# A change to a kernel

A Trainium2 kernel in Tile. Each change is traced through the code before it is run; then its result is given, and at the end why.

## The inputs

From the reference program:

~~~python
D_MODEL = 1024
BATCH = 1
SEQ = 1024
DEPTH = 1
N_META = 16
GRID_W = 64
EXPAND = 2
D_MIX = EXPAND * D_MODEL
GLA_WIDTH = D_MIX // 2
GLA_HEADS = 4
GLA_DV = GLA_WIDTH // GLA_HEADS
GLA_DK = GLA_DV // 2
GLA_KEY_WIDTH = GLA_HEADS * GLA_DK
GLA_GATE_RANK = 16
GLA_TAU = 16.0
GLA_CHUNK = 64
NA_WIDTH = D_MIX - GLA_WIDTH
NA_HEAD_DIM = 64
NA_HEADS = NA_WIDTH // NA_HEAD_DIM
NA_WIN_H_MAX = 8
NA_WIN_W = 16
RMS_EPS = 1e-6
IN_SPLIT_WIDTHS = (GLA_KEY_WIDTH, GLA_KEY_WIDTH, GLA_WIDTH, GLA_GATE_RANK, GLA_GATE_RANK, GLA_WIDTH,
                   NA_WIDTH, NA_WIDTH, NA_WIDTH, NA_WIDTH)
D_IN_PROJ = sum(IN_SPLIT_WIDTHS)
kernel_name = "hybrid_gla_natten_meta_encoder"
_drawn_inputs = setup_inputs
def setup_inputs(seed: int = 0) -> dict:
    key = jax.random.key(seed)
    ks = jax.random.split(key, 16)
    f32 = jnp.float32
    nrm = lambda k, s, sc: jax.random.normal(k, s, f32) * sc
    return {
        "x": nrm(ks[0], (BATCH, SEQ, D_MODEL), 1.0),
        "meta_tokens": nrm(ks[1], (N_META, D_MODEL), 1.0),
        "norm_g": 1.0 + nrm(ks[2], (DEPTH, D_MODEL), 0.02),
        "w_in": nrm(ks[3], (DEPTH, D_MODEL, D_IN_PROJ), D_MODEL ** -0.5),
        "w_decay_fwd": nrm(ks[4], (DEPTH, GLA_GATE_RANK, GLA_KEY_WIDTH), GLA_GATE_RANK ** -0.5),
        "b_decay_fwd": nrm(ks[5], (DEPTH, GLA_KEY_WIDTH), 0.1),
        "w_decay_bwd": nrm(ks[6], (DEPTH, GLA_GATE_RANK, GLA_KEY_WIDTH), GLA_GATE_RANK ** -0.5),
        "b_decay_bwd": nrm(ks[7], (DEPTH, GLA_KEY_WIDTH), 0.1),
        "gla_out_norm_g": 1.0 + nrm(ks[8], (DEPTH, GLA_DV), 0.02),
        "q_norm_g": 1.0 + nrm(ks[9], (DEPTH, NA_HEAD_DIM), 0.02),
        "k_norm_g": 1.0 + nrm(ks[10], (DEPTH, NA_HEAD_DIM), 0.02),
        "rpb": nrm(ks[11], (DEPTH, NA_HEADS, 2 * NA_WIN_H_MAX - 1, 2 * NA_WIN_W - 1), 0.02),
        "meta_bias": nrm(ks[12], (DEPTH, NA_HEADS, N_META), 0.02),
        "w_out": nrm(ks[13], (DEPTH, D_MIX, D_MODEL), D_MIX ** -0.5),
    }
def setup_inputs(seed=0):
    import zlib
    import numpy as np
    out = dict(_drawn_inputs(seed))
    spreads = {}
    factors = {'norm_g': 3.417,
     'b_decay_fwd': 4.758,
     'b_decay_bwd': 4.898,
     'gla_out_norm_g': 7.612,
     'q_norm_g': 8.0,
     'k_norm_g': 8.0,
     'rpb': 8.0,
     'meta_bias': 8.0}
    for name, (base, spread) in spreads.items():
        noise = np.random.default_rng([zlib.crc32(name.encode()), seed]).standard_normal(out[name].shape)
        drawn = base * np.exp(spread * noise) if base else spread * noise
        out[name] = __import__('jax').numpy.asarray(drawn.astype(out[name].dtype))
    for name, factor in factors.items():
        out[name] = (out[name] * factor).astype(out[name].dtype)
    return out
~~~

## The kernel

This version passes the check below. Parts that the changes do not touch are left out, as marked.

~~~python
import heapq
from contextlib import ExitStack
import concourse.bass as bass
import concourse.tile as tile
from concourse import mybir
from concourse._compat import with_exitstack
F32 = mybir.dt.float32
F32R = mybir.dt.float32r
U32 = mybir.dt.uint32
AF = mybir.ActivationFunctionType
OP = mybir.AluOpType
AX = mybir.AxisListType
# ... lines 13 to 16 left out
NKB = 8
# ... lines 18 to 22 left out
class Sched:
    def __init__(self):
        self.pe = 0.0
        self.heap = []
# ... lines 27 to 33 stand in the diff
            if not state:
                state.append(1)
                fn()
        self.n += 1
        heapq.heappush(self.heap, (self.pe + ns, self.n, once))
        return once
    def adv(self, ns):
        self.pe += ns
        while self.heap and self.heap[0][0] <= self.pe:
            heapq.heappop(self.heap)[2]()
    def flush(self):
        while self.heap:
            heapq.heappop(self.heap)[2]()
    def step_filler(self):
        if self.filler is None:
            return False
        try:
            c = next(self.filler)
        except StopIteration:
# ... lines 53 to 83 stand in the diff
    tc: tile.TileContext,
    x: bass.AP,
    xp: bass.AP,
    meta: bass.AP,
# ... lines 88 to 105 left out
):
    nc = tc.nc
    pe, dve, act, pool, sp = nc.tensor, nc.vector, nc.scalar, nc.gpsimd, nc.sync
    S = Sched()
    ctx.enter_context(tc.manual_schedule())
    def f32(ap):
        return ap.bitcast(F32)
    psum = ctx.enter_context(tc.tile_pool(name="psum", bufs=2, space=PSUM))
    dram = ctx.enter_context(tc.tile_pool(name="dram", bufs=1, space=DRAM))
    con = ctx.enter_context(tc.tile_pool(name="con", bufs=1))
    wp = ctx.enter_context(tc.tile_pool(name="wp", bufs=NW))
    shr = ctx.enter_context(tc.tile_pool(name="shr", bufs=4))
    upool_cm = tc.tile_pool(name="upool", bufs=1, side="right")
# ... lines 119 to 121 left out
    def ps_tile(tag, name, bufs):
        return psum.tile([128, 512], F32, tag=tag, name=name, bufs=bufs)
    ident = con.tile([128, 128], F32, name="ident")
# ... lines 125 to 133 left out
        pieces.extend((key, i, a) for i, a in enumerate(aps))
# ... lines 135 to 143 left out
    split = {}
# ... lines 145 to 151 left out
    def piece_split(j):
        if j < len(pieces):
            n = pieces[j][2].shape[1]
            wh = wp.tile([128, 512], F32R, tag="wh", name=f"wh{j}")
            wl = wp.tile([128, 512], F32R, tag="wl", name=f"wl{j}")
            r = raw.pop(j)
            if j % 2 == 0:
                act.activation(wh[:, :n], r[:, :n], AF.Copy)
                pool.tensor_tensor(wl[:, :n], r[:, :n], f32(wh[:, :n]), OP.subtract)
            else:
                dve.tensor_copy(wh[:, :n], r[:, :n])
                dve.tensor_tensor(wl[:, :n], r[:, :n], f32(wh[:, :n]), OP.subtract)
            split[(pieces[j][0], pieces[j][1])] = (wh, wl)
            piece_dma(j + NRAW)
    nsplit = [0]
    def pump():
        piece_split(nsplit[0])
        nsplit[0] += 1
    uh = upool.tile([128, NKB, 1024], F32R, name="uh")
    ul = upool.tile([128, NKB, 1024], F32R, name="ul")
    um = upool.tile([128, NKB, 48], F32R, name="um")
# ... lines 173 to 177 left out
    xt = {}
    def x_load(b, q):
        t = zt_tile(f"x{b}")
        if b == 8:
            q.dma_start(t[:16], meta)
        else:
            q.dma_start(t, xp[b])
        xt[b] = t
    sp.dma_start(gbc, normg)
    x_load(8, act)
    x_load(0, sp)
    for j in range(NRAW):
        piece_dma(j)
    act.dma_start(ident, c_ident)
    act.dma_start(qkg_t, qkg)
# ... lines 193 to 201 stand in the diff
        act.activation(j0[:n], t[:n, :512], AF.Square, accum_out=st[:n, 0:1])
        act.activation(j1[:n], t[:n, 512:], AF.Square, accum_out=st[:n, 1:2])
# ... lines 204 to 209 stand in the diff
                k = 4 * half + kk
                pe.transpose(pt[:, kk * n : kk * n + n], t[:n, k * 128 : k * 128 + 128], ident[:n, :n])
            src = pt[:, : 4 * n].rearrange("p (k n) -> p k n", k=4)
            ks = slice(4 * half, 4 * half + 4)
            if b == 8:
                act.activation(um[:, ks, 0:16], src, AF.Copy)
                dve.tensor_tensor(um[:, ks, 32:48], src, f32(um[:, ks, 0:16]), OP.subtract)
            else:
                cs = slice(b * 128, b * 128 + 128)
                act.activation(uh[:, ks, cs], src, AF.Copy)
                dve.tensor_tensor(ul[:, ks, cs], src, f32(uh[:, ks, cs]), OP.subtract)
        S.adv(900)
    def mm3(ps, ah, al, bh, bl, start, stop):
        pe.matmul(ps, ah, bh, start=start, stop=False)
        pe.matmul(ps, ah, bl, start=False, stop=False)
        pe.matmul(ps, al, bh, start=False, stop=stop)
    def natural(key, b, c0, c1, pump_last=False):
        ps = ps_tile("pd", f"pn_{key[0]}{key[1]}_{b}", 2)
        cs = slice(b * 128, b * 128 + 128)
        for k in range(NKB):
            while (key, k) not in split:
                pump()
            wh, wl = split[(key, k)]
            mm3(ps[:, : c1 - c0], uh[:, k, cs], ul[:, k, cs], wh[:, c0:c1], wl[:, c0:c1], k == 0, k == NKB - 1)
            if pump_last:
                pump()
            yield 3 * (c1 - c0) / 2.4
        return ps
    def transposed(key, half, c0, pump_last=False):
        ps = ps_tile("pd", f"pz_{key[0]}{key[1]}_{c0}_{half}", 2)
        ts = slice(half * 512, half * 512 + 512)
        for k in range(NKB):
            while (key, k) not in split:
                pump()
            wh, wl = split[(key, k)]
# ... lines 245 to 250 left out
    def meta_natural(key, c0, c1):
        ps = ps_tile("pd", f"pm_{key[0]}{key[1]}", 2)
        for k in range(NKB):
            while (key, k) not in split:
                pump()
            wh, wl = split[(key, k)]
# ... lines 257 to 270 left out
    nap = na_stack.enter_context(tc.tile_pool(name="nap", bufs=1))
# ... lines 272 to 278 left out
    def na_static():
        for a in range(2):
            pool.memset(f32(K1[a][:, 8, :]), 0.0)
            pool.memset(f32(K2[a][64 * a : 64 * a + 64, 8, :]), 0.0)
        pool.memset(V0, 0.0)
        pool.memset(f32(MB), 0.0)
        for b0, b1 in ((0, 5), (5, 9)):
            st = zt_tile(f"mask{b0}")
            n = (b1 - b0) * BLK
            for a in range(2):
                act.dma_start(st[64 * a : 64 * a + 64, :n], c_mask[:, b0 * BLK : b1 * BLK])
            sv = st[:, :n].rearrange("p (b t) -> p b t", t=BLK)
            dve.tensor_copy(K2[0][64:128, b0:b1], sv[64:128])
            dve.tensor_copy(K2[1][0:64, b0:b1], sv[0:64])
        ho = zt_tile("hot")
        for a in range(2):
            act.dma_start(ho[64 * a : 64 * a + 64, 0:512], c_hot)
        for e in range(2):
            es = slice(256 * e, 256 * e + 256)
            dve.tensor_copy(Q2[0][e][64:128], ho[64:128, es])
            dve.tensor_copy(Q2[1][e][0:64], ho[0:64, es])
        mb = zt_tile("mb")
        act.dma_start(mb[:, 0:576], mbias)
        mbv = mb[:, 0:576].rearrange("p (h m) -> p h m", h=16)
        for lo in (0, 64):
            dve.tensor_copy(MB[lo : lo + 16], mbv[lo : lo + 16])
        mh = shr.tile([128, 1024], F32R, tag="zt", name="mh", bufs=3)
        mhv = mh[:, 0:576].rearrange("p (h m) -> p h m", h=16)
        for lo in (32, 96):
            dve.tensor_copy(mhv[lo : lo + 32], mbv[lo : lo + 32])
            dve.tensor_tensor(MB[lo : lo + 32], mbv[lo : lo + 32], f32(mhv[lo : lo + 32]), OP.subtract)
    nat, vnat, kvm = {}, {}, {}
    def dense_na(p):
        key = ("na", p)
        vn = nap.tile([128, 8, 128], F32, tag="vnat", name=f"vnat{p}")
        vnat[p] = vn
        nat[p] = []
        def tile_evac(ps, b):
            sq = nap.tile([128, 256], F32, tag="sq", name=f"sq{p}_{b}", bufs=2)
            ss = nap.tile([128, 4], F32, tag="ss", name=f"ss{p}_{b}", bufs=2)
            act.activation(sq, ps[:, 0:256], AF.Square)
            act.activation(vn[:, b, :], ps[:, 256:384], AF.Copy)
            dve.tensor_reduce(ss, sq.rearrange("p (a d) -> p a d", a=4), AX.X, OP.add)
            rstd(ss, ss, 1.0 / 64, 4)
            def fin():
                qk = nap.tile([128, 256], F32, tag="nat", name=f"nat{p}_{b}", bufs=12)
                dve.tensor_tensor(
                    qk.rearrange("p (a d) -> p a d", a=4),
                    ps[:, 0:256].rearrange("p (a d) -> p a d", a=4),
                    ss[:, :, None].to_broadcast([128, 4, 64]),
                    OP.mult,
# ... lines 330 to 346 stand in the diff
        sm = nap.tile([16, 2], F32, tag="kvs", name=f"kvs{p}", bufs=1)
        act.activation(tmp, ps[32:48, 0:256], AF.Copy)
        dve.tensor_tensor(kv, ps[0:16, 0:256], tmp, OP.add)
        act.activation(tmp[:, 0:128], kv[:, 0:128], AF.Square)
        dve.tensor_reduce(sm, tmp[:, 0:128].rearrange("p (a d) -> p a d", a=2), AX.X, OP.add)
        rstd(sm, sm, 1.0 / 64, 2)
        def fin_m():
            dve.tensor_tensor(
                kv[:, 0:128].rearrange("p (a d) -> p a d", a=2),
                kv[:, 0:128].rearrange("p (a d) -> p a d", a=2),
                sm[:, :, None].to_broadcast([16, 2, 64]),
                OP.mult,
# ... lines 359 to 371 stand in the diff
        sp.dma_start(V0[0:32], vn[0:32])
        sp.dma_start(V0[36:92], vn[32:88])
        sp.dma_start(V1[4:100], vn[32:128])
        for g in range(4):
            for b in (g, g + 4):
                sp.dma_start(V0[32:36, b], kv[4 * g : 4 * g + 4, 128:256])
                sp.dma_start(V1[0:4, b], kv[4 * g : 4 * g + 4, 128:256])
        for b, g in ((2, 3), (7, 0)):
            sp.dma_start(V0[124:128, b], kv[4 * g : 4 * g + 4, 128:256])
            sp.dma_start(V1[100:104, b], kv[4 * g : 4 * g + 4, 128:256])
        pm = ps_tile("pt", f"kmt{p}", 1)
        pe.transpose(pm[:, 0:16], kv[:, 0:128], ident[:16, :16])
        dve.tensor_scalar(
            kmr[:, 0:32].rearrange("p (a m) -> p a m", a=2),
            pm[:, None, 0:16].to_broadcast([128, 2, 16]),
            gk_t, None, OP.mult,
        )
        dve.tensor_scalar(kmr[:, 32:36], pm[:, 0:4], gk_t, None, OP.mult)
        km = kmr.rearrange("p (b m) -> p b m", b=9)
        for a in range(2):
            r = slice(64 * a, 64 * a + 64)
            o = slice(64 - 64 * a, 128 - 64 * a)
            ms = slice(MSLOT, MSLOT + 4)
            dve.tensor_copy(K1[a][r, :, ms], km[r])
            dve.tensor_tensor(K2[a][r, :, ms], km[r], f32(K1[a][r, :, ms]), OP.subtract)
# ... lines 397 to 403 stand in the diff
            bs = slice(4 * hb, 4 * hb + 4)
            for a in range(2):
                r = slice(64 * a, 64 * a + 64)
                for d0, s0, n in ((0, 0, 32), (36, 32, 96)):
                    act.activation(K1[a][r, bs, d0 : d0 + n], src[r, :, s0 : s0 + n], AF.Copy, scale=gk_t[r])
                    dve.scalar_tensor_tensor(
                        K2[a][r, bs, d0 : d0 + n], src[r, :, s0 : s0 + n], gk_t[r],
                        f32(K1[a][r, bs, d0 : d0 + n]), OP.mult, OP.subtract,
                    )
                o = slice(64 - 64 * a, 128 - 64 * a)
# ... lines 414 to 421 stand in the diff
        for bb in range(2):
            pe.transpose(pt[:, bb * 128 : bb * 128 + 128], nat[p][2 * i + bb][:, 0:128], ident)
        src = pt[:, 0:256].rearrange("p (b r c) -> p b r c", b=2, r=16, c=8)
        def v(ap):
            return ap.rearrange("p (r b c) -> p b r c", r=16, b=2, c=8)
        for a in range(2):
# ... lines 428 to 430 left out
            q1 = nap.tile([128, 256], F32R, tag=f"Q1_{a}", name=f"Q1_{p}{a}{i}", bufs=2)
            act.activation(v(q2[r]), src[r], AF.Copy)
            dve.tensor_tensor(v(q1[o]), src[r], v(f32(q2[r])), OP.subtract)
            pool.tensor_scalar(q1[r], f32(q2[r]), 1.0, 0.0, OP.mult, OP.add)
            Q1[a] = (q1, q2)
    wt = {}
    def wt_load(head):
        if head < 16:
            t = nap.tile([128, 808], F32, tag="wt", name=f"wt{head}", bufs=3)
            sp.dma_start(t, wtab[head])
            wt[head] = t
    def chunks(i, R):
        w = 92 if R == 0 else 100
        if i in (0, 3):
            tail = 128 if R == 0 else 104
            return [(0, w), (w, w), (2 * w, tail)]
        return [(c * w, w) for c in range(4)]
    def qk(p, i, R, a):
        sb = START_BLOCK[i]
        w, k0 = (92, 0) if R == 0 else (100, 32)
        ps = ps_tile("ps", f"s{p}{i}{R}{a}", 2)
        q1, q2 = Q1[a]
        qs = slice(R * 128, R * 128 + 128)
        dst = ps[:, 0 : 4 * w].rearrange("p (b t) -> p b t", b=4)
# ... lines 455 to 475 stand in the diff
                off = (92 if i == 0 else 0) if R == 0 else 404 + (100 if i == 0 else 0)
                dve.tensor_tensor_reduce(
# ... lines 478 to 499 stand in the diff
                t = nap.tile([128, 512], F32, tag="PT", name=f"PT{p}{i}{R}{a}", bufs=3)
                w = ch[0][1]
                act.activation(t[:w, 0:256], pp[:w, 0:256], AF.Copy)
                w = ch[2][1]
                e = 128 * len(ch)
                dve.tensor_copy(t[:w, 256:e], pp[:w, 256:e])
                PT.append(t)
            return PT
        def pv(u, PT):
            i, R = u
            ch = chunks(i, R)
            if i % 2 == 0 and R == 0:
                po[0] = ps_tile("po", f"po{p}{i}", 1)
            u4 = (i % 2) * 2 + R
            V = V0 if R == 0 else V1
            for c, (c0, w) in enumerate(ch):
# ... lines 516 to 522 left out
            if u4 == 3:
# ... lines 524 to 526 left out
                dve.tensor_tensor(gv, po[0].rearrange("p (i r c) -> p i r c", i=2, r=16, c=16), gv, OP.mult)
                if i == 3:
                    sp.dma_start(o_scr[8 + p], g)
        for s in range(len(units) + 1):
            PT = None
            if prev is not None:
                PT = transposes(*prev)
                pu = prev[0]
                yield ("w", 107 * 2 * len(chunks(*pu)))
            if s < len(units):
                prev = (units[s], *softmax(units[s]))
                yield ("w", 620)
                i, R = units[s]
                if R == 1 and i < 3:
                    q_prep(p, i + 1)
# ... lines 542 to 554 stand in the diff
    G = {}
    def dense_gz(h):
        key = ("gz", h)
        q = zt_tile(f"gq{h}", gpool[0] if h % 2 else None)
        k = zt_tile(f"gk{h}", gpool[0] if h % 2 else None)
        for half in range(2):
            ps = yield from transposed(key, half, 0)
            act.activation(
                seq_view(q)[:, 4 * half : 4 * half + 4],
                ps.rearrange("p (b r c) -> p b r c", b=4, r=16, c=8), AF.Copy, scale=128.0 ** -0.5,
            )
        ps = ps_tile("pd", f"pkm{h}", 2)
        for kk in range(NKB):
            wh, wl = split[(key, kk)]
            pe.matmul(ps[:, 0:48], wh[:, 128:256], um[:, kk, :], start=kk == 0, stop=False)
            pe.matmul(ps[:, 0:16], wl[:, 128:256], um[:, kk, 0:16], start=False, stop=kk == NKB - 1)
            yield 214
        km = shr.tile([128, 32], F32, tag="gkm", name=f"gkm{h}", bufs=2)
        act.activation(km[:, 16:32], ps[:, 32:48], AF.Copy)
        dve.tensor_tensor(km[:, 0:16], ps[:, 0:16], km[:, 16:32], OP.add)
        kmT_g[h] = km
        for half in range(2):
            ps = yield from transposed(key, half, 128, pump_last=half == 1)
            gate_evac(ps, k, half)
        gz[h] = (q, k)
        S.done.add(("gz", h))
        yield 0
    rst = shr.tile([128, 9, 32], F32, tag="rst", name="rst", bufs=1)
    def r_prep():
        RS = G["RS"]
        pool.memset(f32(RS[96:128]), 0.0)
        for b in range(9):
            n = 16 if b == 8 else 128
            pt = ps_tile("pt", f"rt{b}", 1)
            pe.transpose(pt[:32, :n], rst[:n, b], ident[:n, :n])
            if b == 8:
                d = [RS[32 * j : 32 * j + 32, 1024:1040] for j in range(3)]
                s = pt[:32, :16]
            else:
                d = [seq_view(RS[32 * j : 32 * j + 32, 0:1024])[:, b] for j in range(3)]
                s = pt[:32, :128].rearrange("p (r c) -> p r c", r=16)
            act.activation(d[0], s, AF.Copy)
            dve.tensor_tensor(d[1], s, f32(d[0]), OP.subtract)
            act.activation(d[2], s, AF.Copy)
            yield ("w", 107)
            yield ("gap", 800)
    def gv_tile(h, name):
        if h == 0:
            return nap.tile([128, 256], F32, tag="nat", name=name, bufs=12)
        return gpool[0].tile([128, 256], F32, tag="gvst", name=name, bufs=2)
    def dense_gv(h):
        key = ("gv", h)
        n = 288 if h == 0 else 256
        ps = yield from meta_natural(key, 0, n)
        vm = shr.tile([16, 256], F32, tag="gvm", name=f"gvm{h}", bufs=2)
# ... lines 610 to 623 left out
        S.defer(1600, lambda: S.done.add(("gv", h)))
        yield 0
    def dense_gg(h):
        key = ("gg", h)
        g = gpool[0].tile([128, 2, 1024], F32, tag="gt", name=f"gt{h}")
        for f in range(2):
            for half in range(2):
                ps = yield from transposed(key, half, 128 * f, pump_last=f == 1 and half == 1)
# ... lines 632 to 634 left out
        S.done.add(("gg", h))
        yield 0
    def gla_static():
        gp = gpool[0]
        G["wd"] = [gp.tile([128, 512], F32R, name=f"wd{d}") for d in range(2)]
        G["RS"] = gp.tile([128, 1040], F32R, name="RS")
        G["bd"] = gp.tile([128, 2, 4], F32, name="bd")
        G["gn"] = gp.tile([128, 256], F32, name="gn")
        G["tri"] = gp.tile([128, 2, 128], F32, name="tri")
        G["ones"] = gp.tile([128, 128], F32, name="ones")
        sp.dma_start(G["bd"], bdec)
        sp.dma_start(G["gn"], gng)
        sp.dma_start(G["tri"], c_tri)
        pool.memset(G["ones"], 1.0)
        for d in range(2):
            st = gp.tile([128, 1024], F32, tag="ga", name=f"wdst{d}", bufs=2)
            for j in range(3):
                sp.dma_start(st[32 * j : 32 * j + 32, 0:512], wdec[d])
            w = G["wd"][d]
            pool.memset(f32(w[96:128]), 0.0)
            dve.tensor_copy(w[0:96], st[0:96, 0:512])
# ... lines 656 to 688 stand in the diff
                if d == 1:
                    s_in, s_out = s_in[:, ::-1], s_out[:, ::-1]
                dve.tensor_tensor_scan(s_out, ones, s_in, 0.0, OP.mult, OP.add)
# ... lines 692 to 737 stand in the diff
            pt = ps_tile("pt", f"pk{h}{d}{n}", 1)
            pe.transpose(pt[:, 0:128], Ks[d][:, ns], ident)
            kn = gp.tile([128, 128], F32, tag="kn", name=f"kn{h}{d}{n}", bufs=3)
            act.activation(kn, pt[:, 0:128], AF.Copy)
            def u():
                ps = ps_tile("pp", f"pu{h}{d}{n}", 2)
                pe.matmul(ps[:, 0:256], kn, v[:, n], start=True, stop=True)
                return ps
            return u
        nxt = state(1, 7)
# ... lines 748 to 754 stand in the diff
            yield ("w", 540)
            if n < 7:
                T = gp.tile([128, 256], F32, tag="tb", name=f"tb{h}{n}", bufs=2)
                dve.tensor_tensor(T, ps[:, 0:256], SB[:, n], OP.add)
# ... lines 759 to 767 stand in the diff
            act.activation(on, po[:, 0:256], AF.Square, accum_out=st[:, 0:1])
            rstd(st[:, 1:2], st[:, 0:1], 1.0 / 256, 1)
            def p1():
                dve.scalar_tensor_tensor(on, po[:, 0:256], st[:, 1:2], G["gn"], OP.mult, OP.mult)
            def p2():
                f1()
                pt = ps_tile("pt", f"po{h}{n}t", 1)
                for f in range(2):
                    pe.transpose(pt[:, f * 128 : f * 128 + 128], on[:, f * 128 : f * 128 + 128], ident)
                og = gp.tile([128, 2, 128], F32, tag="og", name=f"og{h}{n}", bufs=2)
                dve.tensor_tensor(
                    og, pt[:, 0:256].rearrange("p (f t) -> p f t", f=2), gt[:, :, n * 128 : n * 128 + 128], OP.mult
                )
                sp.dma_start(o_scr[2 * h : 2 * h + 2, :, n * 128 : n * 128 + 128].rearrange("f p t -> p f t"), og)
            f1 = S.defer(1500, p1)
            return f1, S.defer(2500, p2)
        pend = None
        for n in range(8):
            ns = slice(n * 128, n * 128 + 128)
            u = state(0, n) if n < 7 else None
            pa = ps_tile("ps", f"pa{h}{n}", 2)
            for d in range(2):
                pe.matmul(pa[:, d * 128 : d * 128 + 128], Ks[d][:, ns], Qs[d][:, ns], start=True, stop=True)
            at = gp.tile([128, 128], F32, tag="at", name=f"at{h}{n}", bufs=2)
            dve.tensor_tensor(at, pa[:, 128:256], G["tri"][:, 0], OP.mult)
            dve.copy_predicated(at, G["tri"][:, 1].bitcast(U32), pa[:, 0:128])
# ... lines 794 to 796 left out
            po = ps_tile("po", f"po{h}{n}", 1)
            pe.matmul(po[:, 0:256], Qs[0][:, ns], SF, start=True, stop=False)
            if n < 7:
                pe.matmul(po[:, 0:256], Qs[1][:, ns], SB[:, n], start=False, stop=False)
            if u is not None:
                ps = u()
                T = gp.tile([128, 256], F32, tag="tb", name=f"tf{h}{n}", bufs=2)
                dve.tensor_tensor(T, ps[:, 0:256], SF, OP.add)
                SF = gp.tile([128, 256], F32, tag="tf", name=f"sf{h}{n}", bufs=2)
                dve.tensor_scalar(SF, T, cs[0][:, n + 1 : n + 2], None, OP.mult)
            yield ("w", 1290)
            pe.matmul(po[:, 0:256], at, v[:, n], start=False, stop=True)
            if pend is not None:
# ... lines 810 to 859 stand in the diff
        yield from dense_gz(0)
# ... lines 861 to 898 stand in the diff
    "x", "xp", "meta", "normg", "w_na", "w_gz", "w_gv0", "w_gv", "w_gg", "w_o", "wdec", "bdec",
    "gng", "qkg", "wtab", "mbias", "c_mask", "c_hot", "c_ident", "c_tri",
]
def _layout(i):
# ... lines 903 to 912 left out
    gq, gk, gv, rf, rb, gg, nq, nk, nv, ng = np.split(
# ... lines 914 to 923 left out
    L["w_gg"] = np.stack([gg[:, :, 256 * h : 256 * h + 256] for h in range(4)])
    L["w_o"] = a["w_out"][0].reshape(16, 128, 2, 512).transpose(0, 2, 1, 3)
    wd = np.zeros((2, 32, 512), f4)
    wd[0, 0:16] = a["w_decay_fwd"][0]
    wd[1, 16:32] = a["w_decay_bwd"][0]
    L["wdec"] = wd
# ... lines 930 to 1001 left out
~~~

## The check

Each version is built for the chip and then run in the instruction-level simulator with its race detector on. The run must end, and the outputs must be finite and agree with the reference within bounds. A version can fail by a data race, a semaphore race, a deadlock, NaN or inf, wrong values, a read of memory that it has not written, or a refusal by the build. The simulator fills memory that was never written with NaN and refuses most reads of bytes that still belong to an earlier tile. Tile gives a tile its slot at its first write; tiles of one tag take their slots in the order in which the code first writes them, while other ready work may be reordered; a deadlock over slots is found when the kernel is built.

## Change 1, to the kernel above

~~~diff
--- before.py
+++ after.py
@@ -27,7 +27,7 @@
         self.n = 0
         self.filler = None
         self.done = set()
-        self.debt = 0.0
+        self.fill = 0.0
     def defer(self, ns, fn):
         state = []
         def once():
@@ -53,31 +53,28 @@
             self.filler = None
             return False
         self.adv(c)
-        self.debt -= c
+        self.fill += c
         return True
     def until(self, key):
         while key not in self.done:
             if not self.step_filler():
                 self.flush()
                 assert key in self.done, key
-    def run(self, main, ratio):
+    def run(self, main):
         for kind, val in main:
             if kind == "w":
                 self.adv(val)
-                self.debt += val * ratio
-                while self.debt > 0 and self.step_filler():
-                    pass
-                self.debt = min(self.debt, 0.0)
             elif kind == "gap":
                 t = self.pe + val
                 while self.pe < t and self.step_filler():
                     pass
                 if self.pe < t:
                     self.adv(t - self.pe)
+            elif kind == "to":
+                while self.fill < val and self.step_filler():
+                    pass
             elif kind == "need":
                 self.until(val)
-            elif kind == "ratio":
-                ratio = val
 @with_exitstack
 def kernel_body(
     ctx: ExitStack,
@@ -193,9 +190,9 @@
     dve.tensor_tensor(gk_t, qkg_t[:, 0:1], qkg_t[:, 1:2], OP.mult)
     dve.tensor_scalar(gk_t, gk_t, 0.125, None, OP.mult)
     pool.memset(f32(um[:, :, 16:32]), 0.0)
-    def u_prep(b):
+    def u_vec(b):
         n = 16 if b == 8 else 128
-        t = xt.pop(b)
+        t = xt[b]
         j0 = ps_tile("ps", f"j0_{b}", 2)
         j1 = ps_tile("ps", f"j1_{b}", 2)
         st = shr.tile([128, 4], F32, tag="ust", name=f"ust{b}", bufs=2)
@@ -204,6 +201,9 @@
         dve.tensor_tensor(st[:n, 2:3], st[:n, 0:1], st[:n, 1:2], OP.add)
         rstd(st[:n, 3:4], st[:n, 2:3], 1.0 / 1024, 1)
         dve.scalar_tensor_tensor(t[:n], t[:n], st[:n, 3:4], gbc[:n], OP.mult, OP.mult)
+    def u_pe(b):
+        n = 16 if b == 8 else 128
+        t = xt.pop(b)
         for half in range(2):
             pt = ps_tile("pp", f"upt{b}_{half}", 2)
             for kk in range(4):
@@ -330,17 +330,6 @@
                 )
                 nat[p].append(qk)
             S.defer(2200, fin)
-        for b in range(8):
-            if p == 0:
-                u_prep(b)
-                if b + 2 < 8:
-                    x_load(b + 2, sp)
-            ps = yield from natural(key, b, 0, 384)
-            tile_evac(ps, b)
-        if p == 0:
-            na_static()
-            wt_load(0)
-            wt_load(1)
         ps = yield from meta_natural(key, 128, 384)
         kv = nap.tile([16, 256], F32, tag="kvm", name=f"kvm{p}", bufs=1)
         tmp = nap.tile([16, 256], F32, tag="kvt", name=f"kvt{p}", bufs=1)
@@ -359,13 +348,27 @@
             )
         S.defer(2200, fin_m)
         kvm[p] = kv
+        for b in range(8):
+            if p == 0:
+                if b + 1 < 8:
+                    u_vec(b + 1)
+                if b == 7:
+                    na_static()
+                    wt_load(0)
+                    wt_load(1)
+            ps = yield from natural(key, b, 0, 384)
+            tile_evac(ps, b)
+            if p == 0 and b + 1 < 8:
+                u_pe(b + 1)
+                if b + 3 < 8:
+                    x_load(b + 3, sp)
+        S.defer(3500, lambda: S.done.add(("nat", p)))
         g = zt_tile(f"ng{p}")
         zt[("ng", p)] = g
         for half in range(2):
             ps = yield from transposed(key, half, 384, pump_last=half == 1)
             gate_evac(ps, g, half)
         act.activation(g, g, AF.Silu)
-        S.defer(4000, lambda: S.done.add(("na", p)))
         yield 0
     def k_prep(p):
         vn, kv = vnat[p], kvm[p]
@@ -397,7 +400,7 @@
             dve.tensor_copy(K2[a][o, :, ms], f32(MB[o, 2 * p + a]).rearrange("p (b m) -> p b m", b=9))
         yield ("w", 110)
         for hb in range(2):
-            pt = ps_tile("pt", f"kt{p}_{hb}", 1)
+            pt = ps_tile("pp", f"kt{p}_{hb}", 2)
             for bb in range(4):
                 pe.transpose(pt[:, bb * 128 : bb * 128 + 128], nat[p][4 * hb + bb][:, 128:256], ident)
             src = pt.rearrange("p (b t) -> p b t", b=4)
@@ -414,8 +417,6 @@
                 e0, e1 = 4 * hb, 4 * hb + 4 + hb
                 pool.tensor_scalar(K1[a][o, e0:e1], f32(K1[a][r, e0:e1]), 1.0, 0.0, OP.mult, OP.add)
             yield ("w", 430)
-            if hb == 0:
-                yield ("gap", 2500)
     Q1 = {}
     def q_prep(p, i):
         pt = ps_tile("pt", f"qt{p}_{i}", 1)
@@ -455,21 +456,26 @@
         pe.matmul(dst, q1[:, qs], K1[a][:, sb : sb + 4, k0 : k0 + w], start=True, stop=False)
         pe.matmul(dst, q2[:, qs], K2[a][:, sb : sb + 4, k0 : k0 + w], start=False, stop=True)
         return ps
+    NAT_NS = 8 * 3 * NKB * 160.0 + 2 * NKB * 107.0
+    GATE_NS = 2 * NKB * 648.0
+    GLA_NS = 4 * NKB * 648.0 + NKB * 214.0 + 2 * NKB * 120.0 + 8 * 3 * NKB * 120.0
     def attn(p):
-        yield ("need", ("na", p))
+        yield ("need", ("nat", p))
         yield from k_prep(p)
         q_prep(p, 0)
         yield ("w", 220)
-        yield ("gap", 3500)
+        yield ("gap", 5500)
         units = [(i, R) for i in range(4) for R in range(2)]
         prev = None
         po = {}
+        f0 = S.fill
+        f1 = (p + 1) * (NAT_NS + GATE_NS) + (NAT_NS if p < 7 else GLA_NS - 9000.0)
         def softmax(u):
             i, R = u
-            n = chunks(i, R)[-1]
-            n = n[0] + n[1]
+            n = sum(chunks(i, R)[-1])
             mx = nap.tile([128, 4], F32, tag="mx", name=f"mx{p}{i}{R}", bufs=2)
-            Ps, ss = [], []
+            sm = nap.tile([128, 4], F32, tag="sm", name=f"sm{p}{i}{R}", bufs=2)
+            Ps, norms = [], []
             for a in range(2):
                 ps = qk(p, i, R, a)
                 P = nap.tile([128, 400], F32, tag="P", name=f"P{p}{i}{R}{a}", bufs=4)
@@ -478,22 +484,23 @@
                     P[:, :n], ps[:, :n], wt[2 * p + a][:, off : off + n],
                     1.0, -3.0e38, OP.add, OP.max, mx[:, a : a + 1],
                 )
+                dve.tensor_scalar(mx[:, 2 + a : 3 + a], mx[:, a : a + 1], -1.0, None, OP.mult)
+                act.activation(P[:, :n], P[:, :n], AF.Exp, bias=mx[:, 2 + a : 3 + a], accum_out=sm[:, a : a + 1])
                 Ps.append(P)
-            pool.tensor_scalar(mx[:, 2:4], mx[:, 0:2], -1.0, 0.0, OP.mult, OP.add)
-            sm = nap.tile([128, 4], F32, tag="sm", name=f"sm{p}{i}{R}", bufs=2)
-            for a in range(2):
-                act.activation(Ps[a][:, :n], Ps[a][:, :n], AF.Exp, bias=mx[:, 2 + a : 3 + a], accum_out=sm[:, a : a + 1])
-            def norm():
-                dve.reciprocal(sm[:, 2:4], sm[:, 0:2])
-                for a in range(2):
-                    pool.tensor_scalar(Ps[a][:, :n], Ps[a][:, :n], sm[:, 2 + a : 3 + a], 0.0, OP.mult, OP.add)
-            return Ps, S.defer(2600, norm)
+            def norm(a):
+                dve.reciprocal(sm[:, 2 + a : 3 + a], sm[:, a : a + 1])
+                r = sm[:, 2 + a : 3 + a]
+                if a == 0:
+                    dve.tensor_scalar(Ps[a][:, :n], Ps[a][:, :n], r, None, OP.mult)
+                else:
+                    pool.tensor_scalar(Ps[a][:, :n], Ps[a][:, :n], r, 0.0, OP.mult, OP.add)
+            return Ps, [S.defer(1500, lambda: norm(0)), S.defer(2100, lambda: norm(1))]
         def transposes(u, Ps, norm):
-            norm()
             i, R = u
             ch = chunks(i, R)
             PT = []
             for a in range(2):
+                norm[a]()
                 pp = ps_tile("pp", f"pp{p}{i}{R}{a}", 2)
                 for c, (c0, w) in enumerate(ch):
                     pe.transpose(pp[:w, c * 128 : c * 128 + 128], Ps[a][:, c0 : c0 + w], ident)
@@ -542,13 +549,15 @@
                     yield ("w", 220)
                 if s == 2:
                     wt_load(2 * p + 2)
+                t0, t1 = (f0 + (f1 - f0) * (s + x) / 8 for x in (0.35, 1.0))
+                yield ("to", t0)
             else:
-                prev = None
+                yield ("gap", 1500)
             if PT is not None:
-                yield ("gap", 800)
                 pv(pu, PT)
                 yield ("w", 356 * len(chunks(*pu)))
-            yield ("gap", 1200)
+            if s < len(units):
+                yield ("to", t1)
         wt_load(2 * p + 3)
     gz, vm_g, kmT_g, gts = {}, {}, {}, {}
     gpool, opool = [None], [None]
@@ -656,33 +665,39 @@
             dve.tensor_copy(st[64:96, 512:1024], f32(w[64:96]))
             dve.tensor_tensor(w[64:96], st[64:96, 0:512], st[64:96, 512:1024], OP.subtract)
     T16 = 1.0 / 16.0
+    GG_NS = 4 * NKB * 648.0
+    SEG_NS = [GG_NS + GLA_NS] * 3 + [GG_NS + 2 * 16 * 4 * 648.0]
     def gla(h):
         gp = gpool[0]
         yield ("need", ("gz", h))
         yield ("need", ("gv", h))
+        f0 = S.fill
         q, k = gz[h]
         km, vm = kmT_g[h], vm_g[h]
         RS, wd, bd, ones = G["RS"], G["wd"], G["bd"], G["ones"]
         v = gp.tile([128, 8, 256], F32, tag="v", name=f"v{h}")
         sp.dma_start(v, v_scr[h].rearrange("(n p) d -> p n d", p=128))
         hs = slice(h * 128, h * 128 + 128)
-        Qs, Ks, cs = [None, None], [None, None], [None, None]
+        Qs, Ks, cs, am = [None, None], [None, None], [None, None], [None, None]
+        mt = gp.tile([128, 64], F32, tag="mt", name=f"mt{h}")
+        ma, mm_, mg = mt[:, 0:16], mt[:, 16:32], mt[:, 32:48]
         def logsig(ps, d, a, m, n):
             act.activation(a, ps[:, :n], AF.Abs, bias=bd[:, d, h : h + 1])
             dve.tensor_scalar(m, ps[:, :n], bd[:, d, h : h + 1], 0.0, OP.add, OP.min)
-        sf0 = gp.tile([128, 256], F32, tag="tf", name=f"sm{h}", bufs=2)
-        for d in (1, 0):
+        def decay_pe(d):
             a = gp.tile([128, 1024], F32, tag="ga", name=f"ga{h}{d}", bufs=2)
-            m = gp.tile([128, 1024], F32, tag="ga", name=f"gm{h}{d}", bufs=2)
+            m = gp.tile([128, 1024], F32, tag="gm", name=f"gm{h}{d}", bufs=2)
+            am[d] = (a, m)
             for half in range(2):
                 ps = ps_tile("ps", f"pdec{h}{d}{half}", 2)
                 es = slice(half * 512, half * 512 + 512)
                 pe.matmul(ps, wd[d][:, hs], RS[:, es], start=True, stop=True)
                 logsig(ps, d, a[:, es], m[:, es], 512)
-            yield ("w", 440)
             act.activation(a, a, AF.Exp, scale=-1.0)
             act.activation(a, a, AF.Ln, bias=1.0)
             pool.tensor_tensor(m, m, a, OP.subtract)
+        def decay_scan(d):
+            a, m = am[d]
             for n in range(8):
                 ns = slice(n * 128, n * 128 + 128)
                 s_in, s_out = m[:, ns], a[:, ns]
@@ -692,46 +707,41 @@
             av = a.rearrange("p (n t) -> p n t", n=8)
             mv = m.rearrange("p (n t) -> p n t", n=8)
             mid, last = (63, 127) if d == 0 else (64, 0)
+            dve.tensor_tensor(mv, av, av[:, :, mid : mid + 1].to_broadcast([128, 8, 128]), OP.subtract)
             c = gp.tile([128, 8], F32, tag=f"c{d}", name=f"c{h}{d}")
             dve.tensor_copy(c, av[:, :, mid])
             if d == 0:
-                dve.tensor_tensor(c[:, 1:8], c[:, 1:8], av[:, 0:7, last], OP.add)
-                dve.tensor_tensor(c[:, 1:8], c[:, 1:8], av[:, 0:7, mid], OP.subtract)
+                dve.tensor_tensor(c[:, 1:8], c[:, 1:8], mv[:, 0:7, last], OP.add)
             else:
-                dve.tensor_tensor(c[:, 0:7], c[:, 0:7], av[:, 1:8, last], OP.add)
-                dve.tensor_tensor(c[:, 0:7], c[:, 0:7], av[:, 1:8, mid], OP.subtract)
+                dve.tensor_tensor(c[:, 0:7], c[:, 0:7], mv[:, 1:8, last], OP.add)
             act.activation(c, c, AF.Exp, scale=T16)
-            dve.tensor_tensor(mv, av, av[:, :, mid : mid + 1].to_broadcast([128, 8, 128]), OP.subtract)
-            Q = gp.tile([128, 1024], F32, tag=f"Qd{d}", name=f"Qd{h}{d}")
-            K = gp.tile([128, 1024], F32, tag=f"Kd{d}", name=f"Kd{h}{d}")
-            act.activation(K, m, AF.Exp, scale=-T16)
-            dve.tensor_tensor(K, K, k, OP.mult)
-            act.activation(Q, m, AF.Exp, scale=T16)
-            pool.tensor_tensor(Q, Q, q, OP.mult)
-            Qs[d], Ks[d], cs[d] = Q, K, c
-            if d == 0:
-                mt = gp.tile([128, 64], F32, tag="mt", name=f"mt{h}")
-                ps = ps_tile("ps", f"pdm{h}", 2)
-                pe.matmul(ps[:, 0:16], wd[0][:, hs], RS[:, 1024:1040], start=True, stop=True)
-                ma, mm_, mg = mt[:, 0:16], mt[:, 16:32], mt[:, 32:48]
-                logsig(ps, 0, ma, mm_, 16)
-                act.activation(ma, ma, AF.Exp, scale=-1.0)
-                act.activation(ma, ma, AF.Ln, bias=1.0)
-                dve.tensor_tensor(mm_, mm_, ma, OP.subtract)
-                dve.tensor_tensor_scan(mg, ones[:, 0:16], mm_, 0.0, OP.mult, OP.add)
-                dve.tensor_scalar(mt[:, 48:49], mg[:, 15:16], T16, None, OP.mult)
-                act.activation(ma, mg, AF.Exp, scale=-T16, bias=mt[:, 48:49])
-                dve.tensor_tensor(ma, ma, km[:, 0:16], OP.mult)
-                yield ("gap", 4000)
-                pt = ps_tile("pt", f"pkt{h}", 1)
-                pe.transpose(pt[:16, 0:128], ma, ident)
-                kn = gp.tile([16, 128], F32, tag="kmn", name=f"kmn{h}")
-                act.activation(kn, pt[:16, 0:128], AF.Copy)
-                yield ("gap", 1000)
-                ps = ps_tile("ps", f"pum{h}", 2)
-                pe.matmul(ps[:, 0:256], kn, vm, start=True, stop=True)
-                dve.tensor_scalar(sf0, ps[:, 0:256], c[:, 0:1], None, OP.mult)
-            yield ("gap", 6000 if d == 1 else 2000)
+            act.activation(a, m, AF.Exp, scale=T16)
+            act.activation(m, m, AF.Exp, scale=-T16)
+            Qs[d], Ks[d], cs[d] = a, m, c
+        def decay_mul(d):
+            dve.tensor_tensor(Ks[d], Ks[d], k, OP.mult)
+            pool.tensor_tensor(Qs[d], Qs[d], q, OP.mult)
+        pm = ps_tile("pt", f"pdm{h}", 1)
+        pe.matmul(pm[:, 0:16], wd[0][:, hs], RS[:, 1024:1040], start=True, stop=True)
+        decay_pe(1)
+        yield ("w", 540)
+        logsig(pm, 0, ma, mm_, 16)
+        act.activation(ma, ma, AF.Exp, scale=-1.0)
+        act.activation(ma, ma, AF.Ln, bias=1.0)
+        decay_pe(0)
+        yield ("w", 440)
+        yield ("gap", 4000)
+        decay_scan(1)
+        dve.tensor_tensor(mm_, mm_, ma, OP.subtract)
+        dve.tensor_tensor_scan(mg, ones[:, 0:16], mm_, 0.0, OP.mult, OP.add)
+        dve.tensor_scalar(mt[:, 48:49], mg[:, 15:16], T16, None, OP.mult)
+        act.activation(ma, mg, AF.Exp, scale=-T16, bias=mt[:, 48:49])
+        yield ("gap", 4500)
+        decay_mul(1)
+        dve.tensor_tensor(ma, ma, km[:, 0:16], OP.mult)
+        decay_scan(0)
+        yield ("gap", 3000)
+        sf0 = gp.tile([128, 256], F32, tag="tf", name=f"sm{h}", bufs=2)
         SB = gp.tile([128, 8, 256], F32, tag="SB", name=f"SB{h}")
         def state(d, n):
             ns = slice(n * 128, n * 128 + 128)
@@ -748,7 +758,7 @@
         yield ("w", 107)
         for n in range(7, 0, -1):
             u = nxt
-            yield ("gap", 700)
+            yield ("gap", 900)
             if n > 1:
                 nxt = state(1, n - 1)
             ps = u()
@@ -759,9 +769,22 @@
                 dve.tensor_scalar(SB[:, n - 1], T, cs[1][:, n - 1 : n], None, OP.mult)
             else:
                 dve.tensor_scalar(SB[:, n - 1], ps[:, 0:256], cs[1][:, n - 1 : n], None, OP.mult)
+            if n == 6:
+                pt = ps_tile("pt", f"pkt{h}", 1)
+                pe.transpose(pt[:16, 0:128], ma, ident)
+                kn_m = gp.tile([16, 128], F32, tag="kmn", name=f"kmn{h}")
+                act.activation(kn_m, pt[:16, 0:128], AF.Copy)
+            if n == 5:
+                decay_mul(0)
+            if n == 4:
+                ps = ps_tile("ps", f"pum{h}", 2)
+                pe.matmul(ps[:, 0:256], kn_m, vm, start=True, stop=True)
+                dve.tensor_scalar(sf0, ps[:, 0:256], cs[0][:, 0:1], None, OP.mult)
         yield ("need", ("gg", h))
         SF = sf0
         gt = gts[h]
+        f1 = S.fill
+        f2 = f0 + SEG_NS[h]
         def post(n, po):
             st = gp.tile([128, 2], F32, tag="post", name=f"post{h}{n}", bufs=2)
             on = gp.tile([128, 256], F32, tag="on", name=f"on{h}{n}", bufs=2)
@@ -810,50 +833,61 @@
                 pend[1]()
             pend = post(n, po)
             yield ("w", 650)
-            yield ("gap", 1500)
+            yield ("to", f1 + (f2 - f1) * (n + 1) / 8)
         pend[1]()
-    def out_proj(groups):
+    def out_proj():
         op = opool[0]
-        acc = G["acc"]
-        for g in groups:
-            key = ("o", g)
-            oh, ol = {}, {}
-            def load(n):
+        acc = op.tile([128, 8, 1024], F32, name="acc")
+        steps = [(g, n) for g in (2, 3, 0, 1) for n in range(8)]
+        ld, oh, ol = {}, {}, {}
+        def load(j):
+            if j < len(steps):
+                g, n = steps[j]
                 t = op.tile([128, 4, 128], F32, tag="oin", name=f"oin{g}_{n}", bufs=3)
                 sp.dma_start(t, o_scr[4 * g : 4 * g + 4, :, n * 128 : n * 128 + 128].rearrange("f p t -> p f t"))
-                return t
-            def halves(n, t):
-                oh[n] = op.tile([128, 4, 128], F32R, tag="oh", name=f"oh{g}_{n}", bufs=3)
-                ol[n] = op.tile([128, 4, 128], F32R, tag="ol", name=f"ol{g}_{n}", bufs=3)
-                act.activation(oh[n], t, AF.Copy)
-                dve.tensor_tensor(ol[n], t, f32(oh[n]), OP.subtract)
-            ld = {0: load(0), 1: load(1)}
-            halves(0, ld.pop(0))
-            for n in range(8):
-                if n + 2 < 8:
-                    ld[n + 2] = load(n + 2)
-                if n + 1 < 8:
-                    halves(n + 1, ld.pop(n + 1))
-                for f in range(2):
-                    ps = ps_tile("pd", f"pout{g}_{n}_{f}", 2)
-                    for k in range(4):
-                        i = 2 * k + f
-                        while (key, i) not in split:
-                            pump()
-                        wh, wl = split[(key, i)]
-                        mm3(ps, oh[n][:, k], ol[n][:, k], wh, wl, k == 0, k == 3)
-                        if n == 7 and f == 1:
-                            pump()
-                            pump()
-                        yield 648
-                    a = acc[:, n, f * 512 : f * 512 + 512]
-                    dve.tensor_tensor(a, a, ps, OP.add)
-                    if g == 1:
-                        sp.dma_start(out[n * 128 : n * 128 + 128, f * 512 : f * 512 + 512], a)
-    u_prep(8)
+                ld[j] = t
+                if j < 8:
+                    sp.dma_start(acc[:, n], x[n * 128 : n * 128 + 128])
+        def halves(j):
+            if j < len(steps):
+                g, n = steps[j]
+                t = ld.pop(j)
+                oh[j] = op.tile([128, 4, 128], F32R, tag="oh", name=f"oh{g}_{n}", bufs=3)
+                ol[j] = op.tile([128, 4, 128], F32R, tag="ol", name=f"ol{g}_{n}", bufs=3)
+                act.activation(oh[j], t, AF.Copy)
+                dve.tensor_tensor(ol[j], t, f32(oh[j]), OP.subtract)
+        load(0)
+        load(1)
+        load(2)
+        halves(0)
+        for j, (g, n) in enumerate(steps):
+            key = ("o", g)
+            halves(j + 1)
+            load(j + 3)
+            for f in range(2):
+                ps = ps_tile("pd", f"pout{g}_{n}_{f}", 2)
+                for k in range(4):
+                    i = 2 * k + f
+                    while (key, i) not in split:
+                        pump()
+                    wh, wl = split[(key, i)]
+                    mm3(ps, oh[j][:, k], ol[j][:, k], wh, wl, k == 0, k == 3)
+                    if n == 7 and f == 1:
+                        pump()
+                        pump()
+                    yield 648
+                a = acc[:, n, f * 512 : f * 512 + 512]
+                dve.tensor_tensor(a, a, ps, OP.add)
+                if g == 1:
+                    sp.dma_start(out[n * 128 : n * 128 + 128, f * 512 : f * 512 + 512], a)
+    u_vec(8)
+    u_pe(8)
     x_load(1, act)
+    u_vec(0)
     for _ in range(NW):
         pump()
+    u_pe(0)
+    x_load(2, sp)
     def fill_na():
         for p in range(NPAIR):
             yield from dense_na(p)
@@ -861,38 +895,32 @@
         yield from dense_gv(0)
     S.filler = fill_na()
     for p in range(NPAIR):
-        S.run(attn(p), 1.6)
+        S.run(attn(p))
     S.until(("gv", 0))
     S.flush()
     na_stack.close()
     gstack = ExitStack()
     gpool[0] = gstack.enter_context(tc.tile_pool(name="gp", bufs=1))
     gla_static()
+    ostack = ExitStack()
     def fill_gla():
         for h in range(4):
             yield from dense_gg(h)
             if h < 3:
                 yield from dense_gz(h + 1)
                 yield from dense_gv(h + 1)
+        upool_cm.__exit__(None, None, None)
+        opool[0] = ostack.enter_context(tc.tile_pool(name="op", bufs=1, side="right"))
+        yield from out_proj()
+    S.fill = 0.0
     S.filler = fill_gla()
-    S.run(r_prep(), 2.0)
-    for h in range(3):
-        S.run(gla(h), 2.0)
-    S.until(("gg", 3))
+    S.run(r_prep())
+    for h in range(4):
+        S.run(gla(h))
     S.flush()
-    upool_cm.__exit__(None, None, None)
-    ostack = ExitStack()
-    opool[0] = ostack.enter_context(tc.tile_pool(name="op", bufs=1, side="right"))
-    G["acc"] = opool[0].tile([128, 8, 1024], F32, name="acc")
-    for n in range(8):
-        sp.dma_start(G["acc"][:, n], x[n * 128 : n * 128 + 128])
-    S.filler = out_proj((2, 3))
-    S.run(gla(3), 2.0)
     while S.step_filler():
         pass
     S.flush()
-    for c in out_proj((0, 1)):
-        S.adv(c)
     gstack.close()
     ostack.close()
 _INS = [
~~~

### Trace

1. The diff, in order.
- Sched: `debt` and ratios go; `fill` sums filler cost; a new kind "to" steps the filler while `self.fill < val`. "w" no longer steps it.
- `u_prep` is split into `u_vec` (ps banks, `ust`) and `u_pe` (pp banks, um/uh/ul).
- `dense_na`: the meta part moves first, `na_static` goes to b==7, and the done key is now "nat".
- `k_prep`: the kt tile moves from tag pt to tag pp, and a gap goes.
- `attn`: per-head negate, exp and normalise; "to" pacing.
- `gla`: decay split in stages; Qs/Ks now alias the tiles `a` (tag ga) and `m` (tag gm); the meta product moves into the state loop; "to" pacing with `SEG_NS`.
- `out_proj`: one stream of 32 steps, entered from `fill_gla`; `upool_cm` is closed there; head 3 runs beside it.

2. Startup. Is each x tile there before use? x8 and x0 are loaded, then x1 after `u_pe(8)` and x2 after `u_pe(0)`. At b=0, `u_vec(1)` reads x1; `u_pe(1)` pops it and x3 is loaded. At b=5, `u_vec(6)`/`u_pe(6)` use x6, loaded at b=3. At b=7, `u_vec` and `u_pe` are skipped; x7 was consumed at b=6. The zt tag has 3 slots, and `mask0`, first written at b=7, follows x7's last read. `natural(key, 0, ...)` reads uh columns written by `u_pe(0)`, and `meta_natural` reads um, written by `u_pe(8)` with the memset on 16:32. This is ordered by Tile's tracked accesses.

3. NA single-slot tags. `kvm` and `vnat` have one slot each. Can pair p+1 overwrite them before `k_prep(p)`? The "nat" key is set 3500 ns after the eighth natural, so `until` enters only the gate part, which is 2*8*648 = 10368 ns. `k_prep(p)` is then written down before p+1's meta evacuation. Its DMAs from `vn` precede p+1's writes. `nat` has 12 slots: four of p+1 fit at once, and later ones follow `q_prep(p, i)`, paced over 16 "to" points. The schedule looks workable.

4. Softmax. `mx[:, 2+a]` is written by DVE before the exp reads it as bias; `sm` column a comes from `accum_out`, then the reciprocal. `norm[a]()` is called before the transposes of head a. The operands are SBUF, so the pool multiply is legal. The `x` in `for x in (0.35, 1.0)` is local to the generator expression.

5. Decay values. For d=0, c[1:8] gains `mv[:, 0:7, last]`, which is av(last) - av(mid), the same sum as before. `act.activation(a, m, ...)` comes after the last read of av. The in-place exp on m comes after a's. Qs uses +T16 and Ks uses -T16, as before. `mt` is one tile and `ma` is read at n==6, before the next head. Values hold.

6. GLA pacing, head 0. `fill` is zeroed, then `r_prep` runs. It has 9 trips, each with `yield ("gap", 800)`; the filler's steps cost about 648 (the constant in GG_NS), so each gap takes two steps: 18 steps, about 11664 ns, already inside `dense_gg(0)`. Then `f0 = S.fill` is about 11664, and `f2 = f0 + SEG_NS[0]`.
- GG_NS = 4*8*648 = 20736.
- GLA_NS = 20736 + 1712 + 1920 + 23040 = 47408.
- f2 is about 11664 + 68144 = 79808.

7. What does the filler actually have before `dense_gg(1)`? gg(0) 20736; gz(1) 20736 + 1712; gv(1): eight naturals with c1-c0 = 256, at 3*256/2.4 = 320 per step, 64 steps = 20480, whereas the constant uses 360 (the 288-wide head 0); meta about 1712. The sum is about 65376. So f2 lies about 14400 ns inside `dense_gg(1)`. The transposed body's yields are left out; its cost is taken from the constants.

8. What does `dense_gg(1)` write? `g = gpool[0].tile([128, 2, 1024], F32, tag="gt", ...)` gives no bufs, and pool gp has `bufs=1`, so gt has one slot. The first evacuation comes after eight steps, 5184 ns: at fill about 70560. Is gt0 still needed then? `post(n, po)` reads `gt[:, :, n*128 ...]` in p2 for every n to 7.

9. Head 0's loop by hand. The gaps before it (4000+4500+3000+7*900 = 17800) leave fill at about f0+19000 = 31000 = f1. Each trip adds (79808-31000)/8, about 6100. Targets: n=0 37100; n=5 67600; n=6 73700; n=7 79808. The evacuation at 70560 therefore falls in the "to" of n=6, before trip n=7 has emitted anything. gt1's first write is emitted ahead of post(7).

10. Is the margin thin? For n=6 it is about 3100 ns. Head 1 is clearer: it starts about 14400 ns into gg(1), its segment is again 68144 against about 65376 of work, so it ends about 17200 inside gg(2); the evacuation falls about 12000 before f2, still before trip 7. Head 2 is worse by another 2770.

11. Could waits resolve it? gt1 can take the slot only after gt0's release, which depends on all accessors, including the DVE multiply in post(7). `manual_schedule` keeps the written order. The evacuation reads PSUM, which the Trainium skill's PSUM page bars to GpSimd, so ScalarE or VectorE does it. Both run in order (ScalarE and VectorE queues are strict FIFO by the tensor engine page). If ScalarE waits, post(7)'s `act.activation(on, po..., AF.Square)` stands behind it, and the multiply needs that result. If VectorE waits, the multiply itself stands behind it. Either way the wait closes on itself. `gate_evac` is not printed, but the choice does not matter.

12. Did the earlier version avoid this? There, gap steps lowered `debt`, so "w" credit was offset by gap work and the total stayed nearer 50000 to 60000. No absolute target pulled the filler past gv(1).

13. `out_proj`. For head 3, SEG_NS adds 16 steps of 8*648. Even with about 20000 of overshoot it stands near j=19, and `load(22)` is group 0, heads 0 and 1, already written. Group 1 needs j=21 for its load. The DRAM reads are not premature. The freed pools (two ga, two gm against two ga plus four Q/K) shrink gp.

14. Weighing. The values and the NA part close. The filler runs into the next head's gate tile in the single gt slot while the old tile has reads still to be emitted, for heads 0 to 2. That is a circular slot wait, expected to be found when the kernel is built. The remaining uncertainty is the unseen step costs.

Verdict before the run: it deadlocks (chance of passing: 20 in 100).

### Result

The version deadlocked.

~~~text
DeadlockException: Deadlock detected!
Tile gt1_8769 (needed by I-8827, InstActivation from kernel.py::265) is waiting for a slot of tag 'gt' of pool 'gp' (bufs=1); all of that tag's slots are held by gt0_7772.
Tile pz_gg1_128_0_8869 (needed by I-8870, InstMatmult from kernel.py::223) is waiting for a slot of tag 'pd' of pool 'psum' (bufs=2); all of that tag's slots are held by pz_gg1_0_0_8770, pz_gg1_0_1_8828.
If the tiles on a line above must be live at the same time, raise bufs= for their tag or give some of them another tag.
  line 1026, in kernel: with tile.TileContext(nc) as tc:
~~~

## Trying a fix

Steps 8 to 11 found it: `gt1`, written by the activation I-8827, waits for the single `gt` slot of pool `gp`, held by `gt0`. The `pd` line (`pz_gg1_0_0`, `pz_gg1_0_1`) follows from that wait. The planned run-ahead needs two live gate tiles.

~~~diff
--- before.py
+++ after.py
@@ -635,5 +635,5 @@
     def dense_gg(h):
         key = ("gg", h)
-        g = gpool[0].tile([128, 2, 1024], F32, tag="gt", name=f"gt{h}")
+        g = gpool[0].tile([128, 2, 1024], F32, tag="gt", name=f"gt{h}", bufs=2)
         for f in range(2):
             for half in range(2):
~~~

With two slots `gt1` is written while `gt0` is still read, and `gt2` starts only in head 1, after the last read of `gt0`. The second slot costs 8 KiB per partition, which matches what dropping four Qd/Kd tiles for two `gm` tiles freed, so space should hold. Head 2 may end just past `dense_gg(3)`, closing `upool` early but after its last reader. A fault hidden in head 3 beside `out_proj` remains the main risk. Chance of passing: 79 in 100.

The patched version passed the check.

The pass confirms that a second `gt` slot lets the run-ahead pass without a circular wait, and that the pools still fit; the patched version was not run on a chip. It cures the fault for the check and keeps the pacing. It gives up the 8 KiB per partition that the change had freed. The targets `f2` are another place to mend. Where head 2 ends was not shown.

## Why change 1 failed

A tile takes a slot only when the previous holder's last access can finish without it. The rule binds here through `bufs=1` and the order that `manual_schedule` keeps. Before the change, gap steps ran whatever `debt` was and counted against the "w" credit, so "w" added almost no steps to those of the gaps and head 0's filler stopped short of `gv(1)`'s end, and the rest was pulled only by head 1's `("need", ("gv", h))`, after `pend[1]()` had emitted head 0's last gate read.

On a chip. The build stops while the instructions are being ordered, so no program exists and nothing reaches a chip.

The trace in hindsight. Steps 6 to 11 decided it. Step 9 is slightly off: "leave fill at about f0+19000 = 31000 = f1". Recounted with whole steps, the gaps of 4000, 4500 and 3000 take 7, 7 and 5 steps of 648, 12312 ns in all, and the seven of 900 add about 8630, so f1 is about 32600. Trip 6's target becomes about 73900, and the evacuation at 70560 still falls there.

Step 11 left the engine open; the message names an activation. In step 12, the "w" credit alone does not set the total: the old "gap" branch stepped the filler whatever `debt` was. Recounted with whole steps, `r_prep` and head 0 bring the filler to about 49100, short of the 65376 at which `dense_gg(1)` begins.

The filler costs rest on left-out yields of `transposed` and `meta_natural`. The failing run stopped at head 0, so it does not show the overruns of heads 1 and 2 in step 10. The patched version's pass supports the closures in steps 2 to 5 and 13.

To carry over. When pacing of interleaved filler changes to a target, add up from the counter's real start the work up to the filler's next write into a single-slot tag. Compare that with the target reached before the old tile's last reader is written.
